# A change to a kernel

A Trainium2 kernel in raw Bass. Each change is traced through the code before it is run; then its result is given, and at the end why.

## The inputs

From the reference program:

~~~python
D_MODEL = 1024
BATCH = 1
SEQ = 512
DEPTH = 1
HEAD_DIM = 64
MIX_WIDTH = D_MODEL
A_WIDTH = D_MODEL // 4
A_HEADS = A_WIDTH // HEAD_DIM
A_DK = HEAD_DIM
A_DV = HEAD_DIM
B_WIDTH = D_MODEL // 2
B_BLOCKS = B_WIDTH // HEAD_DIM
B_CONV = 4
LRU_C = 8.0
C_WIDTH = MIX_WIDTH - A_WIDTH - B_WIDTH
C_HEADS = C_WIDTH // HEAD_DIM
C_DV = HEAD_DIM
C_DK = C_DV // 2
C_GATE_RANK = 16
C_GATE_NORM = 16.0
CHUNK = 64
D_FF = 2688
FFN_CONV = 3
EPS = 1e-6
F_FLOOR = 1e-20
IN_SIZES = (A_HEADS * A_DK, A_HEADS * A_DK, A_HEADS * A_DV, A_HEADS * A_DV,
            B_WIDTH, B_WIDTH,
            C_HEADS * C_DK, C_HEADS * C_DK, C_WIDTH, C_WIDTH, C_GATE_RANK)
IN_SPLITS = tuple(int(s) for s in np.cumsum(IN_SIZES)[:-1])
IN_COLS = int(sum(IN_SIZES))
DEPTH_2 = 2
Q_BLOCK = 128
N_MIXERS = 2
DIFF_HEADS = 8
DIFF_HEAD_DIM = D_MODEL // (2 * DIFF_HEADS)
SB_HEADS = 16
SB_HEAD_DIM = D_MODEL // SB_HEADS
N_GROUPS = 4
EXPERTS_PER_GROUP = 8
N_EXPERTS = N_GROUPS * EXPERTS_PER_GROUP
def setup_inputs(seed=0):
    out = dict(first_inputs(seed))
    for name, value in second_inputs(seed + 1).items():
        if name != "x":
            out[name + "_2"] = value
    return out
def setup_inputs(seed=0):
    import zlib
    import numpy as np
    out = dict(_drawn_inputs(seed))
    spreads = {}
    factors = {'rg_b_a': 4.77,
     'rg_b_x': 3.14,
     'gla_b_gate': 3.288,
     'gla_norm': 2.746,
     'norm1_g_2': 4.777,
     'norm2_g_2': 3.682,
     'diff_lambda_q2_2': 4.326,
     'diff_lambda_k2_2': 8.0,
     'diff_subln_g_2': 6.368,
     'router_group_b_2': 6.657,
     'router_expert_b_2': 7.187,
     'final_norm_g_2': 2.954}
    for name, (base, spread) in spreads.items():
        noise = np.random.default_rng([zlib.crc32(name.encode()), seed]).standard_normal(out[name].shape)
        drawn = base * np.exp(spread * noise) if base else spread * noise
        out[name] = jnp.asarray(drawn.astype(out[name].dtype))
    for name, factor in factors.items():
        out[name] = (out[name] * factor).astype(out[name].dtype)
    return out
~~~

## The kernel

This version passes the check below. Parts that the changes do not touch are left out, as marked.

~~~python
from contextlib import ExitStack, contextmanager
import concourse.bass as bass
from concourse import mybir
ALU = mybir.AluOpType
ACT = mybir.ActivationFunctionType
AX_X = mybir.AxisListType.X
F32 = mybir.dt.float32
I32 = mybir.dt.int32
U8 = mybir.dt.uint8
P = 128
T = 512
TT = T // P
D = 1024
KD = D // P
EPS = 1e-6
SUBLN_EPS = 1e-5
HEAD = 64
# ... lines 18 to 31 left out
GROUPS, PER_GROUP = 4, 8
E = GROUPS * PER_GROUP
HID = 512
KH = HID // P
BLOCK = 64
# ... lines 37 to 47 left out
class Chain:
    def __init__(self, eng, sem):
        self.eng, self.sem, self.n = eng, sem, 0
# ... lines 51 to 54 left out
    def after(self, n):
        self.eng.wait_ge(self.sem, n)
# ... lines 57 to 65 left out
class Stream:
    def __init__(self, kit, landed, count):
        self.kit, self.landed, self.pieces, self.count, self.at = kit, landed, [], list(count), []
        self.slots, self.slot, self.before, self.held = list(range(RING)), [], [], {}
    def rotate(self, *slots):
        self.slots = list(slots)
# ... lines 72 to 85 left out
    def view(self, n, chunks=KD, cols=512):
# ... lines 87 to 89 left out
    def wait(self, eng, n):
        eng.wait_ge(self.landed[self.slot[n]], self.at[n])
    def load(self, sp, n):
        before = self.before[n]
        if before:
            sp.wait_ge(self.kit.used[before.group][before.used], before.used_at)
        for dst, src in self.pieces[n].loads:
            sp.dma_start(dst, src).then_inc(self.landed[self.slot[n]], 16)
class Norm:
    def __init__(self, k, sems, counts, i, xn, apart):
        self.sems, self.counts, self.i, self.xn = sems, counts, i, xn
        self.banks = lambda tt: (k.ps[:, tt, :], k.ps[:, TT + tt, :]) if apart else (k.ps[:, 2 * tt, :], k.ps[:, 2 * tt + 1, :])
        self.ss, self.vr, self.rt, self.rstd = k.ss, k.vr, k.rt, k.rstd
    def after(self, eng, name, n):
        eng.wait_ge(self.sems[name], self.i * self.counts[name] + n)
NORM_COUNTS = {"sq": TT, "var": TT, "root": TT, "rstd_set": TT, "xn": TT, "turned": TT, "hT_act": TT, "hT_dve": TT}
ROW_NORM_COUNTS = {"sq": TT, "var": TT, "root": TT, "rstd_set": TT, "normed": TT}
def squares_scalar(act, k, s, tt, x_ready):
    x_ready(act, tt)
    col = slice(tt, tt + 1)
    act.activation(s.xn[:, tt, :], k.x[:, tt, :], ACT.Square, accum_out=s.ss[:, col]).then_inc(s.sems["sq"], 1)
    s.after(act, "var", tt + 1)
    act.activation(s.rt[:, col], s.vr[:, col], ACT.Sqrt).then_inc(s.sems["root"], 1)
def var_vector(dve, s, tt):
    col = slice(tt, tt + 1)
    s.after(dve, "sq", tt + 1)
    dve.tensor_scalar(s.vr[:, col], s.ss[:, col], 1.0 / D, EPS, ALU.mult, ALU.add).then_inc(s.sems["var"], 1)
def root_vector(dve, s, tt):
    col = slice(tt, tt + 1)
    s.after(dve, "root", tt + 1)
    dve.reciprocal(s.rstd[:, col], s.rt[:, col]).then_inc(s.sems["rstd_set"], 1)
    s.after(dve, "rstd_set", tt + 1)
# ... lines 122 to 124 left out
def scaled_vector(dve, k, s, tt):
    rstd_vector(dve, s, tt)
    dve.tensor_scalar(s.xn[:, tt, :], k.x[:, tt, :], s.rstd[:, tt:tt + 1], None, ALU.mult).then_inc(s.sems["xn"], 1)
def turn_tensor(pe, k, s, tt):
# ... lines 129 to 131 left out
        mm = pe.transpose(bank[:, c % 4 * P:(c % 4 + 1) * P], s.xn[:, tt, c::KD], k.ident[:, :])
    mm.then_inc(s.sems["turned"], 1)
def turned_scalar(act, k, s, tt):
    s.after(act, "turned", tt + 1)
    for c in range(4, KD):
        ins = act.activation(k.hT[:, c, tt * P:(tt + 1) * P], s.banks(tt)[1][:, (c - 4) * P:(c - 3) * P], ACT.Identity,
                             bias=s.shift(c), scale=s.gain(c))
    ins.then_inc(s.sems["hT_act"], 1)
def turned_vector(dve, k, s, tt):
# ... lines 141 to 144 left out
    ins.then_inc(s.sems["hT_dve"], 1)
def hT_ready(eng, s, tiles=TT):
# ... lines 147 to 151 left out
def gained_vector(dve, k, s, tt, gain):
    dve.scalar_tensor_tensor(out=k.x[:, tt, :], in0=k.x[:, tt, :], scalar=s.rstd[:, tt:tt + 1], in1=gain,
                             op0=ALU.mult, op1=ALU.mult).then_inc(s.sems["normed"], 1)
def features(pe, out, w, cols, x, chunks=KD):
    for c in range(chunks):
        mm = pe.matmul(out, w[:, c, cols], x[:, c, :], start=(c == 0), stop=(c == chunks - 1))
    return mm
def tokens(pe, out, x, tt, w, chunks=KD):
    for c in range(chunks):
        mm = pe.matmul(out, x[:, c, tt * P:(tt + 1) * P], w[:, c, :], start=(c == 0), stop=(c == chunks - 1))
# ... lines 162 to 175 left out
def job_order():
# ... lines 177 to 179 left out
    for n, (j, pieces) in enumerate(STEPS):
        gates = step_gates(n)
# ... lines 182 to 215 left out
def preps_for(unit):
    t, kind, i, _ = unit
# ... lines 218 to 238 left out
def first_block_tensor(pe, k):
# ... lines 240 to 308 left out
    def out_pair(tile, pair):
# ... lines 310 to 316 left out
        for c in range(TT):
            head = 2 * t if t < 2 else 2 * pair
            col = c % 2 * 256 + head * HEAD
# ... lines 320 to 348 left out
    for tt in range(TT):
# ... lines 350 to 377 left out
    for n, (j, pieces) in enumerate(STEPS):
        gates = step_gates(n)
# ... lines 380 to 408 left out
    for tt in range(TT):
# ... lines 410 to 412 left out
        for tt in range(TT):
# ... lines 414 to 418 left out
    for tt in range(TT):
# ... lines 420 to 423 left out
def first_block_scalar(act, k):
# ... lines 425 to 469 left out
    def head_norm(ready, m):
# ... lines 471 to 473 left out
        act.activation(k.onorm[:, :, :].rearrange("p t c -> p (t c)"), k.ps[:, 2:4, :].rearrange("p b c -> p (b c)"), ACT.Square).then_inc(s.osq, 1)
        act.wait_ge(s.ovar, m + 1)
        act.activation(k.hrt[:, m, :], k.hvar[:, m, :], ACT.Sqrt).then_inc(s.oroot, 1)
# ... lines 477 to 479 left out
    act.activation(k.sp_e[:, :], k.sp_e[:, :], ACT.Exp, scale=-1.0).then_inc(s.par_act, 1)
# ... lines 481 to 498 left out
    def decay_gate():
# ... lines 500 to 502 left out
        act.activation(k.f2c, k.f2c, ACT.Exp, scale=-1.0).then_inc(s.par_act, 1)
        act.wait_ge(s.par_act, 6)
        act.activation(k.f2c, k.f2c, ACT.Ln, bias=k.one_col, scale=1.0).then_inc(s.ln_ready, 1)
    def decays(tiles):
        act.wait_ge(s.par_pool, 1)
        for t in tiles:
            act.activation(k.th(t), k.ga[:, t, :], ACT.Tanh, scale=k.sp8[:, t:t + 1]).then_inc(s.B_tanh, 1)
            act.wait_ge(s.B_tanh, t + 1)
            act.activation(k.ga[:, t, :], k.ga[:, t, :], ACT.Exp, scale=k.sp8n[:, t:t + 1]).then_inc(s.B_a, 1)
    def roots(tiles):
        for t in tiles:
            act.wait_ge(s.B_square, t + 1)
            act.activation(k.th(t), k.th(t), ACT.Sqrt).then_inc(s.B_sqrt, 1)
    empty(18)
    for n, (j, _) in enumerate(STEPS):
# ... lines 518 to 547 left out
def first_block_vector(dve, k, ch):
# ... lines 549 to 613 left out
    def empty(t, kind, i=0, pair=0):
# ... lines 615 to 624 left out
        elif kind == "state":
# ... lines 626 to 628 left out
            for c in range(TT - 1):
                for h in range(tile.heads):
                    own = slice(h * HEAD, (h + 1) * HEAD)
                    r = tile.rows(h)
                    src = (a[r, c * P + h * HEAD:c * P + (h + 1) * HEAD] if t < 2 else
# ... lines 634 to 720 left out
    def head_sums(m):
        dve.wait_ge(s.osq, m + 1)
        sq = k.onorm[:, :, :].rearrange("p t (h d) -> p (t h) d", d=HEAD)
        ch.link(dve.tensor_reduce(k.hss[:, m, :], sq, AX_X, ALU.add))
        dve.tensor_scalar(k.hvar[:, m, :], k.hss[:, m, :], 1.0 / HEAD, EPS, ALU.mult, ALU.add).then_inc(s.ovar, 1)
    def head_scale(m, v, normed):
        dve.wait_ge(s.oroot, m + 1)
        sq = k.onorm[:, :, :].rearrange("p t (h d) -> p (t h) d", d=HEAD)
# ... lines 729 to 732 left out
        dve.tensor_tensor(k.onorm[:, :, :], k.onorm[:, :, :], v[:, :, 256:512], ALU.mult).then_inc(normed, 1)
# ... lines 734 to 745 left out
    for tt in range(TT):
        dve.wait_ge(s.w_out_done, tt + 1)
        for half in range(2):
# ... lines 749 to 889 left out
def ffn_tensor(pe, k):
# ... lines 891 to 908 left out
    for group in range(GROUPS_FFN):
        base = 4 * (group % 2)
        weights = weights_of(k, group)
# ... lines 912 to 934 left out
    for step in range(DOWN_STEPS):
        group = GROUPS_FFN + step
        half, r, sub = step // 4, step // 2 % 2, step % 2
# ... lines 938 to 943 left out
        weights = weights_of(k, group)
# ... lines 945 to 973 left out
    for half in range(2):
# ... lines 975 to 977 left out
    for tt in range(TT):
# ... lines 979 to 984 left out
def ffn_scalar(act, k):
# ... lines 986 to 1007 left out
    for half in range(2):
# ... lines 1009 to 1011 left out
        act.copy(k.down_part, k.ps[:, 7 * half, :]).then_inc(s.ffn_first_out, 1)
def ffn_vector(dve, k, ch, a):
# ... lines 1014 to 1035 left out
    def convolve(n, g):
        if n >= 2:
            dve.wait_ge(s.ffn_gelu, n - 1)
        out, src = k.conv[:, (n - 1) % 2, :], k.gpad[:, (n - 1) % 2, :]
# ... lines 1040 to 1083 left out
        add = lambda x, y: dve.tensor_tensor(x, x, y, ALU.add)
# ... lines 1085 to 1110 left out
    dve.wait_ge(s.gain_landed, 16)
    for tt in range(TT):
# ... lines 1113 to 1117 left out
        dve.wait_ge(k.row_norm.sems["normed"], tt + 1)
# ... lines 1119 to 1173 left out
        mm = pe.matmul(value_bank(k, v, n)[:, tt * 256:(tt + 1) * 256], x[:, c, tt * P:(tt + 1) * P], w[:, c, :],
                       start=(tt == 0 and c == 0), stop=(c == 3), skip_group_check=True)
    return mm
def values_tensor(pe, k, a, tt, between=None):
# ... lines 1178 to 1187 left out
def values_late_tensor(pe, k, a, v, tiles, before=None, behind=None):
# ... lines 1189 to 1201 left out
        for tt in tiles:
# ... lines 1203 to 1211 left out
def groups_tensor(pe, k, a):
    inputs = activations(k)
    for g in range(len(a.groups)):
# ... lines 1215 to 1220 left out
        weights = {1: w11, 2: w21, 3: w22, 4: t4, 5: t1, 6: t2, 7: w12}
# ... lines 1222 to 1252 left out
def sb_qkv_tensor(pe, k, a, t, cb):
    def third_placed():
        pe.wait_ge(cb.x_ready, TT - 1)
# ... lines 1256 to 1258 left out
    values_tensor(pe, k, a, 0, lambda: pe.wait_ge(cb.x_ready, 2))
# ... lines 1260 to 1263 left out
    values_late_tensor(pe, k, a, 0, (0,), lambda: pe.wait_ge(cb.x_ready, TT), lambda: turn_tensor(pe, k, a.norm, TT - 1))
# ... lines 1265 to 1303 left out
def input_sum(dve, k, a, n, tt):
    low, high, own = slice(0, 4), slice(4, 8), slice(tt * P, (tt + 1) * P)
    first, last = own, slice((tt + 2) * P, (tt + 3) * P)
# ... lines 1307 to 1332 left out
def value_third_vector(dve, k, a, v, ch):
    _, x12, x21, x22 = value_parts(k, v)
# ... lines 1335 to 1395 left out
    for _ in range(n):
# ... lines 1397 to 1399 left out
        c, tt, half = n // 4, n // 2 % 2, n % 2
# ... lines 1401 to 1406 left out
        mm = pe.matmul(k.ps[:, 2 * tt + half, :], k.oT[:, c, tt * P:(tt + 1) * P],
                       a.stream.view(a.first_piece + 6 + half)[:, c, :], start=(c == 0), stop=(c == KD - 1))
# ... lines 1409 to 1412 left out
        for half in range(2):
            a.stream.wait(pe, a.first_piece + 6 + half)
    for tt in range(TT):
# ... lines 1416 to 1432 left out
def out_proj_vector(dve, k, a, m, gate, tmp):
    dve.wait_ge(a.gate_ready, 1)
    for tt in range(TT):
        dve.wait_ge(a.out, tt + 1)
        halves = [t.rearrange("p (h n) -> p h n", h=2) for t in (tmp, gate)]
        dve.tensor_tensor(halves[0], k.ps[:, 2 * tt:2 * tt + 2, :], halves[1], ALU.mult).then_inc(a.gated, 1)
        dve.wait_ge(a.gated, tt + 1)
        dve.tensor_tensor(k.x[:, tt, :], k.x[:, tt, :], tmp, ALU.add).then_inc(a.x_ready, 1)
        dve.wait_ge(a.x_ready, tt + 1)
# ... lines 1442 to 1445 left out
def out_proj_scalar(act, k, a, m):
    def x_ready(eng, tt):
        eng.wait_ge(a.x_ready, tt + 1)
    for tt in range(TT):
# ... lines 1450 to 1459 left out
def diff_tensor(pe, k, a):
# ... lines 1461 to 1469 left out
    def turn(i):
# ... lines 1471 to 1473 left out
        for kt in range(i % TT + 1):
            cols = slice(kt * P, (kt + 1) * P)
# ... lines 1476 to 1488 left out
        for tt in range(TT):
# ... lines 1490 to 1509 left out
def diff_scalar(act, k, a):
    def exps(i):
        h, qt = divmod(i, TT)
        kw = (qt + 1) * P
        if h >= 3 and qt == 0:
            act.wait_ge(a.var, h - 2)
        for m in range(2):
# ... lines 1517 to 1519 left out
            act.activation(buf, buf, ACT.Exp, bias=k.nmax[:, i % 4, m:m + 1], scale=-1.0, accum_out=total).then_inc(a.exped, 1)
# ... lines 1521 to 1526 left out
    def squares(h):
        act.wait_ge(a.valued, TT * h + TT)
        if h:
            act.wait_ge(a.var, h)
        act.activation(k.square, k.ps[:, 6 + h % 2, :], ACT.Square).then_inc(a.squared, 1)
    def head_out(h):
        act.wait_ge(a.head_turned, h + 1)
        act.activation(k.oT[:, h, :], k.ps[:, 6 + h % 2, :], ACT.Copy, scale=k.subln[:, 0:1]).then_inc(a.oT_out, 1)
# ... lines 1535 to 1543 left out
def diff_vector(dve, k, a, ch):
# ... lines 1545 to 1562 left out
    def variance(h):
        total, var, root = k.first_sum[:, h % 3, :], k.head_var, k.head_root
# ... lines 1565 to 1572 left out
        dve.tensor_scalar(root.bitcast(I32), var.bitcast(I32), -0.5, RSQRT_BITS, ALU.mult, ALU.add).then_inc(a.var, 1)
    def normed(h):
        dve.wait_ge(a.rooted, h + 1)
        if h:
            dve.wait_ge(a.head_turned, h)
        dve.tensor_tensor(k.hd.rearrange("p (t d) -> p t d", t=TT), k.ps[:, 6 + h % 2, :].rearrange("p (t d) -> p t d", t=TT),
                          k.head_root.unsqueeze(2).to_broadcast([P, TT, P]), ALU.mult).then_inc(a.head_normed, 1)
# ... lines 1580 to 1589 left out
def diff_gpsimd(pool, k, a):
    def newton(h):
        y, t, steps = k.head_root, k.head_step, 4 * NEWTON * h
        pool.wait_ge(a.var, h + 1)
# ... lines 1594 to 1621 left out
def sb_tensor(pe, k, a):
    def scores(p):
        for c, (c0, _, tiles) in enumerate(SB_CHUNKS):
# ... lines 1625 to 1654 left out
    def values(p):
# ... lines 1656 to 1659 left out
        for kt in range(TT):
            for h in range(2):
                col = (2 * p + h) * HEAD
# ... lines 1663 to 1686 left out
def sb_scalar(act, k, a):
# ... lines 1688 to 1690 left out
    for p in range(SB_PAIRS + 1):
        if p >= 3:
            out(p - 3)
        if p < SB_PAIRS:
# ... lines 1695 to 1700 left out
            act.activation(log, log, ACT.Exp, scale=-1.0).then_inc(a.steps, 1)
            act.wait_ge(a.steps, 2 * p + 2)
            for h in range(2):
                act.activation(log[:, h, :], log[:, h, :], ACT.Ln, bias=k.one_col, scale=1.0).then_inc(a.logged, 1)
# ... lines 1705 to 1754 left out
        sp, carry = k.log[h // 2 % 2][:, h % 2, :], k.carry[:, h % 4, :]
# ... lines 1756 to 1767 left out
        mm = pe.matmul(k.ps[:, 2 * tt, 0:36], k.hT[:, c, tt * P:(tt + 1) * P], k.rw[:, c, :], start=(c == 0), stop=(c == KD - 1))
# ... lines 1769 to 1773 left out
    for src in range(TT):
        mm = pe.matmul(rank[:, src + 1:TT + 1, :], k.ones[:, :], k.sel[:, src:src + 1, :].to_broadcast([P, TT - src, E]),
                       start=(src == 0), stop=(src == TT - 1), skip_group_check=True)
# ... lines 1777 to 1783 left out
        mm = pe.matmul(k.ps[:, 3, 0:2 * PAIRS], k.slot_hot[:, n, :], k.row_hot[:, n, :, :].rearrange("p v g -> p (v g)"),
                       start=(n == 0), stop=(n == 2 * TT - 1))
# ... lines 1786 to 1789 left out
        mm = pe.matmul(k.ps[:, 7, 0:PAIRS], k.slot_hot[:, n, :], k.weight_hot[:, n, :], start=(n == 0), stop=(n == 2 * TT - 1))
    mm.then_inc(m.tabled, 1)
    keep_clock(pe, k, 5, 6)
def router_vector(dve, k, m, ch):
# ... lines 1794 to 1836 left out
    for tt in range(TT):
# ... lines 1838 to 1857 left out
    for half in range(2):
# ... lines 1859 to 1881 left out
    dve.tensor_scalar(k.meta[0:1, 0:1], f("pairs_more")[0:1, 0:1], float(E // 2 - 1), None, ALU.add).then_inc(m.routed, 1)
# ... lines 1883 to 1889 left out
def last_pair(eng, k, m):
    eng.wait_ge(m.routed, 1)
    return eng.value_load(k.meta[0:1, 0:1], min_val=E // 2 - 1, max_val=PAIRS - 1)
def moe_places(k, pair):
    ring = [k.ring[:, slot, :] for slot in range(RING)]
    if pair == 1:
        return k.spare[0:2], [k.spare[2], ring[0]], ring[1:3]
    if pair == 2:
        return ring[3:5], [ring[5], k.spare[0]], k.spare[1:3]
    return ring[0:2], ring[2:4], ring[4:6]
def moe_sync(sp, k, m, a, t):
    def weights(source, dst, expert, landed):
        src = source[bass.ds(expert, 1), :, :].rearrange("a (p k) n -> p (a k n)", p=P)
        sp.dma_start(dst, src).then_inc(landed, 16)
    def half_weights(source, dst, expert, chunks, half, landed):
        n = SLOT_F // 2
        src = source[expert, :, :].rearrange("(p k) n -> p k n", k=chunks)[:, half * chunks // 2:(half + 1) * chunks // 2, :]
        sp.dma_start(dst[:, half * n:(half + 1) * n].rearrange("p (k n) -> p k n", k=chunks // 2), src).then_inc(landed, 16)
# ... lines 1908 to 1927 left out
    sp.wait_ge(a.x_ready, TT)
# ... lines 1929 to 1932 left out
    sp.wait_ge(t.y_stored, 16)
    up(1, 0, m.up1_landed)
    places = moe_places(k, 1)
    for half in range(2):
        if half:
            sp.wait_ge(m.gated, 2)
# ... lines 1939 to 1941 left out
        half_weights(m.w_down, places[2][0], 2, KH, half, m.down1_landed)
    sp.wait_ge(m.upped, 2)
    down(1, 1, m.down1_landed)
    gate(2, 0, m.gate_landed)
    sp.wait_ge(m.downed, 2)
    gate(2, 1, m.gate_landed)
    up(2, 0, m.up_landed)
    sp.wait_ge(m.gated, 3)
    up(2, 1, m.up_landed)
    down(2, 0, m.down_landed)
    sp.wait_ge(m.upped, 3)
    down(2, 1, m.down_landed)
    gate(3, 0, m.gate1_landed)
    sp.wait_ge(m.downed, 3)
    gate(3, 1, m.gate1_landed)
    up(3, 0, m.up1_landed)
    sp.wait_ge(m.gated, 4)
    up(3, 1, m.up1_landed)
    down(3, 0, m.down1_landed)
    sp.wait_ge(m.upped, 4)
    down(3, 1, m.down1_landed)
    def later(i, gate_landed, up_landed, down_landed):
        experts = [sp.value_load(k.meta[0:1, bass.ds(i * 2 + 1 + b, 1)], min_val=0, max_val=E - 1) for b in range(2)]
        gates, ups, downs = moe_places(k, 0)
        sp.wait_ge(m.gated, i + 1)
        for b in range(2):
            weights(m.w_gate, gates[b], experts[b], gate_landed)
        sp.wait_ge(m.upped, i + 1)
        for b in range(2):
            weights(m.w_up, ups[b], experts[b], up_landed)
        sp.wait_ge(m.downed, i + 1)
        for b in range(2):
            weights(m.w_down, downs[b], experts[b], down_landed)
# ... lines 1975 to 1982 stand in the diff
def moe_tensor(pe, k, m, t):
    halves = (slice(0, BLOCK), slice(BLOCK, P))
    def hidden(i, pair, gate_landed, up_landed, first=False):
        places = moe_places(k, pair)
        pe.wait_ge(m.x_landed, i * 16 + 16)
        for c in range(KD):
            mm = pe.transpose(k.ps[:, c // 4, c % 4 * P:(c % 4 + 1) * P], k.xg[:, c::KD], k.ident[:, :])
        mm.then_inc(m.x_turned, 1)
        pe.wait_ge(m.xT_act, i + 1)
        pe.wait_ge(m.xT_dve, i + 1)
        pe.wait_ge(m.hidden, i + 1)
        for kind, (landed, done) in enumerate(((gate_landed, m.gated), (up_landed, m.upped))):
            pe.wait_ge(*landed)
            for c in range(KD):
                for b, slots in enumerate(halves):
                    w = places[kind][b].rearrange("p (k n) -> p k n", k=KD)
                    mm = pe.matmul(k.ps[slots, 2 + kind, :], k.xT[:, c, slots], w[:, c, :],
# ... lines 2000 to 2004 left out
        for c in range(KH):
            mm = pe.transpose(k.ps[:, 4, c * P:(c + 1) * P], k.hid[:, c::KH], k.ident[:, :])
# ... lines 2007 to 2009 left out
    def results(pair, landed):
        pe.wait_ge(*landed)
        for half in range(2):
            mm = down_half(pe, k, moe_places(k, pair)[2], half)
        mm.then_inc(m.downed, 1)
    for opened in (m.x_turned, m.gated, m.upped, m.downed, m.h_turned):
        pe.sem_inc(opened, 1)
    for pair in range(4):
        gate_landed, up_landed, down_landed = ((m.gate_landed, m.up_landed, m.down_landed),
# ... lines 2019 to 2023 left out
    last = last_pair(pe, k, m)
# ... lines 2025 to 2030 left out
        for b, slots in enumerate((slice(0, BLOCK), slice(BLOCK, P))):
# ... lines 2032 to 2035 left out
def moe_scalar(act, k, m):
    def pair(i):
        act.wait_ge(m.x_turned, i + 2)
        act.wait_ge(m.upped, i + 1)
        for c in range(KD // 2):
            ins = act.activation(k.xT[:, c, :], k.ps[:, 0, c * P:(c + 1) * P], ACT.Identity,
                                 bias=m.norm.shift(c), scale=m.norm.gain(c))
        ins.then_inc(m.xT_act, 1)
        act.wait_ge(m.gated, i + 2)
# ... lines 2045 to 2047 left out
        act.copy(k.hTt[:, :, :].rearrange("p c s -> p (c s)"), k.ps[:, 4, :]).then_inc(m.hT_out, 1)
    pair(0)
    pair(1)
    last = last_pair(act, k, m)
# ... lines 2052 to 2054 left out
def moe_vector(dve, k, m, a, t, ch):
    def hidden(i):
        dve.wait_ge(m.x_turned, i + 2)
        dve.wait_ge(m.upped, i + 1)
# ... lines 2059 to 2062 left out
        dve.wait_ge(m.upped, i + 2)
# ... lines 2064 to 2066 left out
    def results(i):
        dve.wait_ge(m.downed, i + 2)
        dve.wait_ge(t.y_stored, i * 16 + 16)
        dve.tensor_tensor(k.ys[:, :], k.ps[:, 5:7, :].rearrange("p b c -> p (b c)"), k.gate_m[:, :], ALU.mult).then_inc(m.y_dve, 1)
# ... lines 2071 to 2077 left out
    last = last_pair(dve, k, m)
    with dve.Fori(0, last - 2) as i:
        hidden(i + 2)
        results(i + 2)
    hidden(last)
    last_slots_vector(dve, k, m, ch, last, t.whole)
def last_slots_vector(dve, k, m, ch, last, whole):
    ch.mark(dve.tensor_copy(k.last_weight, k.slot_weight[:, bass.ds(last, 1)]))
    for tt in range(TT):
        done = ch.mark(dve.tensor_scalar(k.last_token[:, tt:tt + 1], k.slot_token[:, bass.ds(last, 1)], -float(tt * P), None, ALU.add))
    dve.wait_ge(m.hidden, last + 2)
    ch.after(done)
    for tt in range(TT):
        done = ch.mark(dve.tensor_scalar(k.last_hot[:, tt, :], k.count_up, k.last_token[:, tt:tt + 1], k.last_weight,
                                         ALU.is_equal, ALU.mult))
    for n, tt in enumerate(whole):
        for c in range(2):
            weight = k.weights[:, c * TT + tt:c * TT + tt + 1]
            done = ch.mark(dve.tensor_scalar(k.last_diag[:, 2 * n + c, :], k.ident[:, :], weight, None, ALU.mult))
    ch.after(done)
def last_results_tensor(pe, k, t, cb):
    pe.wait_ge(t.down_landed, 32)
# ... lines 2100 to 2105 stand in the diff
        pe.wait_ge(t.loaded[tt], 16)
    for half in range(2):
        cols = slice(half * 512, (half + 1) * 512)
        out = k.ps[:, bank + half, :]
        mm = pe.matmul(out, k.last_hot[:, tt, :], k.ys[:, cols], start=True, stop=not whole)
        for c in range(2 * whole):
            mm = pe.matmul(out, k.last_diag[:, 2 * t.whole.index(tt) + c, :], k.yg[:, 2 * tt + c, cols], start=False, stop=(c == 1))
    mm.then_inc(cb.placed, 1)
def combine_vector(dve, k, t, cb, tt, choices=(0, 1)):
    dve.wait_ge(t.loaded[tt], 16)
    for c in choices:
        dve.scalar_tensor_tensor(out=k.x[:, tt, :], in0=k.yg[:, 2 * tt + c, :], scalar=k.weights[:, c * TT + tt:c * TT + tt + 1],
                                 in1=k.x[:, tt, :], op0=ALU.mult, op1=ALU.add).then_inc(cb.combined, 1)
        dve.wait_ge(cb.combined, 2 * tt + c + 1)
def last_results_vector(dve, k, cb, half):
    dve.wait_ge(cb.halves, half + 1)
    cols = slice(half * 512, (half + 1) * 512)
    dve.tensor_tensor(k.ys[:, cols], k.ps[:, 5 + half, :], k.gate_m[:, cols], ALU.mult).then_inc(cb.ys_set, 1)
def placed_vector(dve, k, cb, tt, bank):
    dve.wait_ge(cb.placed, tt + 1)
    halves = k.x[:, tt, :].rearrange("p (h n) -> p h n", h=2)
    dve.tensor_tensor(halves, k.ps[:, bank:bank + 2, :], halves, ALU.add).then_inc(cb.x_ready, 1)
    dve.wait_ge(cb.x_ready, tt + 1)
def table_constants_gpsimd(pool, k, m):
    it = k.table_i
# ... lines 2131 to 2139 left out
def moe_gpsimd(pool, k, m, t):
    for tt in range(TT):
        m.norm.after(pool, "xn", tt + 1)
        pool.dma_start(k.x_rows[tt * P:(tt + 1) * P, :], k.xn[:, tt, :])\
            .then_inc(m.rows_stored if tt + 1 < TT else t.y_stored, 16)
    pool.memset(k.xg, 0.0).then_inc(m.xg_clear, 1)
def moe_rows_gpsimd(pool, k, w, m, a, t, l):
# ... lines 2147 to 2149 left out
    def scatter():
        rows = bass.IndirectOffsetOnAxis(ap=k.index_y, axis=0)
        pool.indirect_dma_start(t.y_rows, rows, k.ys, None, bounds_check=2 * T - 1, oob_is_err=False).then_inc(t.y_stored, 16)
    pool.wait_ge(m.rows_stored, 16 * (TT - 1))
    pool.wait_ge(t.y_stored, 16)
# ... lines 2155 to 2158 left out
    if l == 1:
        gain = w["final_norm_g"].rearrange("(a d) -> a d", a=1).to_broadcast([P, D])
        pool.dma_start(k.gain_2, gain).then_inc(a.gain_landed, 16)
    pool.wait_ge(a.gate_landed, 32 * 2)
    pool.tensor_tensor(k.gate_m, k.gate_m, k.gate_m_b, ALU.add).then_inc(a.gate_ready, 1)
    last = last_pair(pool, k, m)
    with pool.Fori(0, last) as i:
        pool.wait_ge(m.x_turned, i + 2)
        pool.tensor_copy(k.index_x, k.index[:, bass.ds(i + 1, 1)]).then_inc(m.xg_clear, 1)
# ... lines 2168 to 2172 left out
        pool.tensor_copy(k.index_y, k.index[:, bass.ds(i + PAIRS, 1)]).then_inc(m.y_indexed, 1)
# ... lines 2174 to 2193 left out
    for i, half in enumerate(LEVELS):
# ... lines 2195 to 2203 left out
    it = k.iota_i
# ... lines 2205 to 2210 left out
def parameters_vector(dve, k):
    s = k.s
    dve.wait_ge(s.rows_turned, 1)
    dve.tensor_copy(k.cols[:, :], k.ps[:, 7, 0:PARAMS]).then_inc(s.cols_ready, 1)
# ... lines 2215 to 2224 left out
def lambda_vector(dve, k):
# ... lines 2226 to 2231 left out
    dve.tensor_scalar(k.subln[:, :], k.col("subln", 0), 1.0 - LAMBDA_INIT, None, ALU.mult).then_inc(s.lam_steps, 1)
# ... lines 2233 to 2240 left out
def modulation_gpsimd(pool, k):
# ... lines 2242 to 2250 left out
    for l in range(2):
        for i, v in enumerate((0, 1, 3, 4)):
            pool.dma_start(k.mod[:, l, i, :], k.mod_rows[l, v, :].rearrange("(p k) -> p k", p=P)).then_inc(s.mod_landed, 16)
            pool.dma_start(k.modb[:, l, i, :], k.ada_b[l, v * D:(v + 1) * D].rearrange("(p k) -> p k", p=P)).then_inc(s.mod_landed, 16)
# ... lines 2255 to 2277 left out
def gate_row_loads(pool, k, a, l, v, out, tmp):
    pool.dma_start(out, k.mod_rows[l, v:v + 1, :].to_broadcast([P, D])).then_inc(a.gate_landed, 16)
    pool.dma_start(tmp, k.ada_b[l:l + 1, v * D:(v + 1) * D].to_broadcast([P, D])).then_inc(a.gate_landed, 16)
# ... lines 2281 to 2299 left out
    k.ps = ctx.enter_context(nc.psum_tensor("ps", [P, 8, 512], F32))
# ... lines 2301 to 2310 left out
    k.ident, k.ones, k.before = sb("ident", [P, P]), sb("ones", [P, P]), sb("before", [P, P])
    k.masks = sb("masks", [P, N_LEVELS, P], U8)
    k.cols = sb("cols", [P, PARAMS])
    k.col = lambda name, i: k.cols[:, PARAM_AT[name] + i:PARAM_AT[name] + i + 1]
# ... lines 2315 to 2321 left out
    k.ss, k.vr, k.rt, k.rstd = (sb(n, [P, TT]) for n in ("ss", "vr", "rt", "rstd"))
    k.meta = sb("meta", [1, 2 + MAX_BLOCKS], I32)
    k.xn_first, k.xn, k.xn_late = at(10764, TT, D), at(0, TT, D), at(10752, TT, D)
# ... lines 2325 to 2351 left out
    k.gain_1, k.zero, k.first_product, k.down_part = at(14852, D), at(15876, 512), at(17080, HALF_T), at(11780, T)
# ... lines 2353 to 2387 left out
    k.slot_token, k.slot_weight, k.last_token, k.last_weight = at(keep + 50, PAIRS), at(keep + 74, PAIRS), at(keep + 98, TT), at(keep + 102, 1)
    assert keep + 103 <= 17792
    k.last_hot, k.last_diag = at(10240, TT, P), at(9216, 4, P)
    k.xg, k.xT, k.sg, k.hid, k.hTt, k.ys = (at(8192, D), at(9216, KD, P), at(10240, HID), at(10752, HID), at(11264, KH, P),
                                            at(11776, D))
# ... lines 2393 to 2404 left out
    k.weights = route_at["weights"]
    route_at["w1"], route_at["w2"] = (k.weights[:, c * TT:(c + 1) * TT].rearrange("p (t a) -> p t a", a=1) for c in range(2))
    k.rw, k.rb = at(17792, KD, 36), at(18080, 36)
    k.gate_m, k.gate_m_b = at(off, D), at(off + D, D)
    off += 2 * D
    assert off + D <= 17336, off
    k.gain_2 = at(off, D)
    k.yg = at(0, 2 * TT, D)
def semaphores(nc, prefix, names):
    return [nc.alloc_semaphore(name=prefix + n) for n in names.split()]
@contextmanager
def part(nc):
    before = nc.snapshot_sems()
# ... lines 2418 to 2421 left out
def norm_group(nc, k, where, homes, rows):
    norm, row = ({name: nc.alloc_semaphore(name=where + prefix + name) for name in counts} if n else {}
# ... lines 2424 to 2426 left out
def piece(st, src, c0, n, at=0, width=512, chunks=KD):
    view = st.view(len(st.pieces), chunks, width)
    return view[:, :, at:at + n], src[:, :, c0:c0 + n]
def plan_first_block(k, w):
# ... lines 2431 to 2455 left out
    for half in (1, 0):
# ... lines 2457 to 2462 left out
    for group in range(0, GROUPS_FFN, 2):
        src = (gate, value)[group // 2 % 2]
# ... lines 2465 to 2467 left out
    for i, (half, r) in enumerate(DOWN_ORDER):
# ... lines 2469 to 2476 left out
    for half in range(2):
        st.add([piece(st, rows_tiled(w_out), half * 512, 512)], a, "out", TT)
def first_semaphores(nc, k):
    s = k.s = Kit()
    (s.constants, s.VA_gated, s.pool_chain, s.dve_chain,
# ... lines 2482 to 2488 left out
     s.dist_steps) = semaphores(
# ... lines 2490 to 2502 left out
    s.osq, s.ovar, s.oroot = semaphores(nc, "", "osq ovar oroot")
    return s
def layer_semaphores(nc, k, w, l, norm1, norm2):
# ... lines 2506 to 2508 left out
    a.piece_at = {n: i for i, (n, _) in enumerate(QKV_PIECES[("diff", "sb")[l]])}
    a.stream, a.first_piece = (k.stream1, k.stream2)[l], (k.diff_piece, 0)[l]
    (a.proj, a.proj_act, a.out, a.gated, a.x_ready, a.gate_landed, a.gate_ready, a.scored, a.valued,
     a.exped, a.oT_out) = semaphores(
        nc, f"attention{l}_", """proj proj_act out gated x_ready gate_landed gate_ready scored valued exped oT_out""")
    if l == 0:
        (a.biased, a.weighed, a.turned, a.turned_out, a.squared, a.var, a.newton, a.rooted, a.head_normed, a.head_turned) = semaphores(
            nc, "diff_", """biased weighed turned turned_out squared var newton rooted head_normed head_turned""")
    else:
        (a.steps, a.logged, a.softplus, a.summed, a.later_ready, a.gain_landed, a.masked, a.added, a.carried) = semaphores(
            nc, "sb_", """steps logged softplus summed later_ready gain_landed masked added carried""")
# ... lines 2520 to 2525 left out
    else:
        a.prod, a.first_out, a.evac, a.sums, a.mixed = semaphores(nc, "sb_", "prod first_out evac sums mixed")
        a.prod_at = a.first_at = a.evac_at = a.sums_at = a.mixed_at = 0
    k.used[("diff", "sb")[l]] = {"proj": a.proj, "out": a.out, "evac": a.evac}
    (m.router_landed, m.logits, m.diffs, m.exps, m.chosen, m.ranked, m.routed, m.rows_stored, m.x_landed,
     m.x_turned, m.xT_act, m.xT_dve, m.gate_landed, m.up_landed, m.down_landed, m.gated, m.upped, m.downed, m.hidden,
     m.silu, m.h_turned, m.hT_out, m.y_dve, m.xg_clear, m.y_indexed, m.table_ready, m.hot, m.tabled, m.indexed,
     m.gate1_landed, m.up1_landed, m.down1_landed, m.half_gated) = semaphores(
        nc, f"moe{l}_", """router_landed logits diffs exps chosen ranked routed rows_stored x_landed x_turned xT_act
        xT_dve gate_landed up_landed down_landed gated upped downed hidden silu h_turned hT_out y_dve
        xg_clear y_indexed table_ready hot tabled indexed
        gate1_landed up1_landed down1_landed half_gated""")
    m.w_gate, m.w_up, m.w_down = (w[n][l] for n in ("expert_w_gate", "expert_w_up", "expert_w_down"))
    a.norm, m.norm = norm1, norm2
    for v, n in enumerate((norm1, norm2)):
        n.gain = lambda c, v=v: k.mod[:, l, 2 * v + 1, c:c + 1]
# ... lines 2542 to 2554 stand in the diff
        diff_gpsimd(pool, k, a)
    else:
        pool.memset(k.minus_ones, -1.0)
        pool.memset(k.far, 0.0).then_inc(a.later_ready, 1)
        pool.wait_ge(a.later_ready, 1)
        pool.affine_select(out=k.far, in_=k.far, compare_op=ALU.is_gt, fill=-F_FAR, base=0,
                           pattern=[[1, P]], channel_multiplier=-1)
        pool.affine_select(out=k.minus_later, in_=k.minus_ones, compare_op=ALU.is_ge, fill=0.0, base=0,
                           pattern=[[-1, P]], channel_multiplier=1).then_inc(a.later_ready, 1)
# ... lines 2564 to 2566 left out
    t = k.tails[l]
# ... lines 2568 to 2570 left out
def router_loads(sp, k, w, m, l):
# ... lines 2572 to 2574 left out
    sp.dma_start(k.rb[:, GROUPS:36], w["router_expert_b"][l:l + 1].rearrange("a g e -> a (g e)").to_broadcast([P, E]))\
        .then_inc(m.router_landed, 16)
def small_loads(sp, k, w):
    s = k.s
    for i, name in enumerate(("q1", "k1", "q2", "k2")):
# ... lines 2580 to 2584 left out
    for l in range(2):
        for i, name in enumerate(("norm1_g", "norm2_g")):
            sp.dma_start(k.gains[:, 2 + 2 * l + i, :], w[name][l].rearrange("(p k) -> p k", p=P)).then_inc(s.gains_landed, 16)
def first_part(nc, k, w):
# ... lines 2589 to 2593 left out
    def x_landed(eng, tt):
        eng.wait_ge(s.x_landed[tt], 16)
    def x1(eng, tt):
        eng.wait_ge(s.x1_ready, 2 * tt + 2)
    def x2(eng, tt):
        eng.wait_ge(s.x2_ready, tt + 1)
    def x2_normed(eng, tt):
        eng.wait_ge(k.row_norm.sems["normed"], tt + 1)
    with nc.Block() as block:
        @block.sync
        def _(sp):
# ... lines 2605 to 2620 left out
        def _(pool):
# ... lines 2622 to 2627 left out
            pool.dma_start(k.gain_1, w["norm_final"].rearrange("(a d) -> a d", a=1).to_broadcast([P, D])).then_inc(s.gain_landed, 16)
# ... lines 2629 to 2638 left out
        def _(act):
# ... lines 2640 to 2675 left out
        def _(pe):
# ... lines 2677 to 2684 left out
        def _(dve):
# ... lines 2686 to 2711 left out
            out_proj_vector(dve, k, a, m, k.gate_diff, k.tmp_diff)
            router_vector(dve, k, m, ch)
            moe_vector(dve, k, m, a, k.tails[0], ch)
def second_part(nc, k, w, out):
    first, last = (combine_semaphores(nc, l) for l in range(2))
    tail_semaphores(k.tails[1], 1, lambda name: nc.alloc_semaphore(name=name))
    chain, stored = semaphores(nc, "second_", "dve_chain stored")
    (norm1, norm2), (final,) = norm_group(nc, k, "second_", ((k.xn, False), (k.xn, False)), 1)
    norm1.banks = lambda tt: (k.ps[:, 6, :], k.ps[:, 7, :])
# ... lines 2721 to 2728 stand in the diff
            for n in range(8):
                a.stream.load(sp, n)
            router_loads(sp, k, w, m, 1)
            moe_sync(sp, k, m, a, k.tails[1])
            for tt in range(TT):
                final.after(sp, "normed", tt + 1)
                sp.dma_start(out[0, tt * P:(tt + 1) * P, :], k.x[:, tt, :]).then_inc(stored, 16)
            sp.wait_ge(stored, 16 * TT)
        @block.gpsimd
        def _(pool):
            attention_gpsimd(pool, k, w, a, m, 1)
        @block.scalar
        def _(act):
            act.preload_act_table(ACT.Sqrt)
            for tt in range(TT):
                squares_scalar(act, k, norm1, tt, x_ready)
                if tt == 2:
                    qkv_scalar(act, k, a)
                turned_scalar(act, k, norm1, tt)
            groups_scalar(act, k, a)
            act.preload_act_table_set("natural_log_exp_and_others")
            sb_scalar(act, k, a)
            out_proj_scalar(act, k, a, m)
# ... lines 2752 to 2759 stand in the diff
            last_results_tensor(pe, k, t, first)
            for tt in range(2):
                placed_tensor(pe, k, t, first, tt, 2 * tt)
            sb_qkv_tensor(pe, k, a, t, first)
            pe.wait_ge(a.later_ready, 2)
            sb_tensor(pe, k, a)
# ... lines 2766 to 2774 stand in the diff
            t = k.tails[0]
            combine_vector(dve, k, t, first, 0)
            last_results_vector(dve, k, first, 0)
            combine_vector(dve, k, t, first, 1, (0,))
            last_results_vector(dve, k, first, 1)
            combine_vector(dve, k, t, first, 1, (1,))
            for tt in range(TT):
                placed_vector(dve, k, first, tt, (0, 2, 4, 4)[tt])
                if tt in (1, 2):
# ... lines 2784 to 2795 left out
                        input_sum(dve, k, a, n, 0)
                if tt + 2 < TT:
                    combine_vector(dve, k, t, first, tt + 2)
            for n in range(4):
                input_sum(dve, k, a, n, 1)
            values_vector(dve, k, a, ch)
            groups_vector(dve, k, a, ch)
            dve.wait_ge(a.later_ready, 2)
            sb_vector(dve, k, a)
# ... lines 2805 to 2825 stand in the diff
        place(k, nc, ctx)
        k.mod_parts = nc.dram_tensor("modulation_parts", [4, ADA_PIECES * 512], F32).ap()
        k.mod_dram = nc.dram_tensor("modulation", [1, ADA_PIECES * 512], F32).ap()
        k.mod_rows = k.mod_dram.rearrange("a (l v n) -> (a l) v n", l=2, v=6)
        k.x_rows = nc.dram_tensor("token_rows", [T, D], F32).ap()
        k.tails = [Kit(), Kit()]
        for l, t in enumerate(k.tails):
            t.y_rows = nc.dram_tensor(f"output_rows{l}", [2 * T, D], F32).ap()
        tail_semaphores(k.tails[0], 0, lambda name: ctx.enter_context(nc.semaphore(name)))
        k.ada_b, k.rg_w_a, k.rg_w_x = w["ada_b"], w["rg_w_a"], w["rg_w_x"]
# ... lines 2836 to 2842 left out
        k.stream2 = Stream(k, k.stream1.landed, k.stream1.count)
# ... lines 2844 to 2885 left out
~~~

## The check

Each version is built for the chip and then run in the instruction-level simulator with its race detector on. The run must end, and the outputs must be finite and agree with the reference within bounds. A version can fail by a data race, a semaphore race, a deadlock, NaN or inf, wrong values, a read of memory that it has not written, or a refusal by the build. The simulator fills memory that was never written with NaN and refuses most reads of bytes that still belong to an earlier tile. The race detector takes semaphore waits and drains, with what follows from them, as order. Queue order serves between TensorE's matmuls and transposes, except in the row-tile case below; on another engine it does not order a compute instruction's write after an earlier compute instruction's read, whatever the distance. It also counts as data races, when nothing orders them, two engines on one PSUM bank and 32-partition quadrant, reads included; two matmuls from different row tiles of one tiling mode into one bank and quadrant; and two Pool instructions in which different Q7 cores both read or both write the same 16 partitions, the cores being counted from each operand's start partition. A wait on an engine's compute instruction covers its earlier compute instructions. Most reads of SBUF or PSUM bytes last written under another tensor's name are refused, padding included.

## Change 1, to the kernel above

~~~diff
--- before.py
+++ after.py
@@ -1975,8 +1975,30 @@
     last = last_pair(sp, k, m)
     with sp.Fori(0, last - 4) as i:
         later(i + 4, m.gate_landed, m.up_landed, m.down_landed)
-    later(last, m.gate1_landed, m.up1_landed, t.down_landed)
+    if not t.by_halves:
+        later(last, m.gate1_landed, m.up1_landed, t.down_landed)
+        sp.wait_ge(t.y_stored, last * 16 + 16)
+        load_results(sp, k, t)
+        return
+    experts = [sp.value_load(k.meta[0:1, bass.ds(last * 2 + 1 + b, 1)], min_val=0, max_val=E - 1) for b in range(2)]
+    gates, ups, downs = moe_places(k, 0)
+    def down_part(chunks, cols):
+        for b in range(2):
+            src = m.w_down[bass.ds(experts[b], 1), :, :].rearrange("a (p k) n -> p (a k) n", p=P)[:, chunks, cols]
+            sp.dma_start(downs[b].rearrange("p (k n) -> p k n", k=KH)[:, chunks, cols], src).then_inc(t.down_landed, 16)
+    sp.wait_ge(m.gated, last + 1)
+    for b in range(2):
+        weights(m.w_gate, gates[b], experts[b], m.gate1_landed)
+    sp.wait_ge(m.upped, last + 1)
+    for b in range(2):
+        weights(m.w_up, ups[b], experts[b], m.up1_landed)
+    sp.wait_ge(m.downed, last + 1)
+    down_part(slice(0, KH), slice(0, 512))
     sp.wait_ge(t.y_stored, last * 16 + 16)
+    load_results(sp, k, t)
+    down_part(slice(0, KH // 2), slice(512, D))
+    down_part(slice(KH // 2, KH), slice(512, D))
+def load_results(sp, k, t):
     for tt in range(TT):
         src = t.y_rows.rearrange("(c t p) d -> p t c d", c=2, t=TT)[:, tt, :, :]
         sp.dma_start(k.yg[:, 2 * tt:2 * tt + 2, :], src).then_inc(t.loaded[tt], 16)
@@ -2100,6 +2122,76 @@
     for half in range(2):
         down_half(pe, k, moe_places(k, 0)[2], half).then_inc(cb.halves, 1)
     pe.wait_ge(cb.ys_set, 2)
+FINAL_BANKS = (5, 7)
+def final_results_tensor(pe, k, t, cb):
+    def down_part(half, chunks):
+        for c in chunks:
+            for b, slots in enumerate((slice(0, BLOCK), slice(BLOCK, P))):
+                w = moe_places(k, 0)[2][b].rearrange("p (k n) -> p k n", k=KH)
+                mm = pe.matmul(k.ps[slots, FINAL_BANKS[half], :], k.hTt[:, c, slots], w[:, c, half * 512:(half + 1) * 512],
+                               start=(c == 0), stop=(c == KH - 1))
+        return mm
+    def place_half(tt, half):
+        mm = pe.matmul(k.ps[:, 2 * tt + half, :], k.last_hot[:, tt, :], k.ys[:, half * 512:(half + 1) * 512], start=True, stop=True)
+        mm.then_inc(cb.placed_right if half else cb.placed, 1)
+    pe.wait_ge(t.down_landed, 32)
+    down_part(0, range(KH)).then_inc(cb.halves, 1)
+    pe.wait_ge(cb.ys_set, 1)
+    for tt in range(TT):
+        place_half(tt, 0)
+    pe.wait_ge(t.down_landed, 64)
+    down_part(1, range(KH // 2))
+    pe.wait_ge(t.down_landed, 96)
+    down_part(1, range(KH // 2, KH)).then_inc(cb.halves, 1)
+    pe.wait_ge(cb.ys_set, 2)
+    for tt in range(TT):
+        place_half(tt, 1)
+def final_half_vector(dve, k, cb, tt, half):
+    dve.wait_ge(cb.placed_right if half else cb.placed, tt + 1)
+    cols = slice(half * 512, (half + 1) * 512)
+    dve.tensor_tensor(k.x[:, tt, cols], k.ps[:, 2 * tt + half, :], k.x[:, tt, cols], ALU.add)\
+        .then_inc(cb.right_ready if half else cb.left_ready, 1)
+def final_ys_vector(dve, k, cb, half):
+    dve.wait_ge(cb.halves, half + 1)
+    cols = slice(half * 512, (half + 1) * 512)
+    dve.tensor_tensor(k.ys[:, cols], k.ps[:, FINAL_BANKS[half], :], k.gate_m[:, cols], ALU.mult).then_inc(cb.ys_set, 1)
+def final_vector(dve, k, t, cb, a, final):
+    def normed(tt):
+        root_vector(dve, final, tt)
+        dve.wait_ge(cb.right_ready, tt + 1)
+        gained_vector(dve, k, final, tt, k.gain_2)
+    combine_vector(dve, k, t, cb, 0)
+    combine_vector(dve, k, t, cb, 1, (0,))
+    final_ys_vector(dve, k, cb, 0)
+    combine_vector(dve, k, t, cb, 1, (1,))
+    final_half_vector(dve, k, cb, 0, 0)
+    combine_vector(dve, k, t, cb, 2)
+    final_half_vector(dve, k, cb, 1, 0)
+    final_half_vector(dve, k, cb, 2, 0)
+    combine_vector(dve, k, t, cb, 3)
+    final_half_vector(dve, k, cb, 3, 0)
+    final_ys_vector(dve, k, cb, 1)
+    dve.wait_ge(cb.left_squared, TT)
+    dve.tensor_scalar(k.vr[:, 0:TT], k.last_token, 1.0 / D, EPS, ALU.mult, ALU.add).then_inc(final.sems["var"], 1)
+    dve.wait_ge(a.gain_landed, 16)
+    for tt in range(TT):
+        final_half_vector(dve, k, cb, tt, 1)
+        if tt:
+            normed(tt - 1)
+    normed(TT - 1)
+def final_scalar(act, k, cb, final):
+    for tt in range(TT):
+        act.wait_ge(cb.left_ready, tt + 1)
+        act.activation(final.xn[:, tt, 0:512], k.x[:, tt, 0:512], ACT.Square, accum_out=k.last_token[:, tt:tt + 1])\
+            .then_inc(cb.left_squared, 1)
+    for tt in range(TT):
+        col = slice(tt, tt + 1)
+        act.wait_ge(cb.right_ready, tt + 1)
+        act.activation(final.xn[:, tt, 512:D], k.x[:, tt, 512:D], ACT.Square, accum_out=k.ss[:, col]).then_inc(final.sems["sq"], 1)
+        if tt == 0:
+            final.after(act, "var", 1)
+        final.after(act, "sq", tt + 1)
+        act.activation(k.rt[:, col], k.ss[:, col], ACT.Sqrt, bias=k.vr[:, col], scale=1.0 / D).then_inc(final.sems["root"], 1)
 def placed_tensor(pe, k, t, cb, tt, bank):
     whole = tt in t.whole
     if whole:
@@ -2542,13 +2634,16 @@
         n.shift = lambda c, v=v: k.mod[:, l, 2 * v, c:c + 1]
     return a, m
 def tail_semaphores(t, l, new):
-    t.whole = (TT - 2, TT - 1) if l else ()
+    t.whole, t.by_halves = (), l == 1
     t.y_stored, t.down_landed = new(f"tail{l}_y_stored"), new(f"tail{l}_down_landed")
     t.loaded = [new(f"tail{l}_loaded{tt}") for tt in range(TT)]
 def combine_semaphores(nc, l):
     cb = Kit()
     cb.halves, cb.ys_set, cb.placed, cb.combined, cb.x_ready = semaphores(
         nc, f"combine{l}_", "halves ys_set placed combined x_ready")
+    if l:
+        cb.placed_right, cb.left_ready, cb.right_ready, cb.left_squared = semaphores(
+            nc, f"combine{l}_", "placed_right left_ready right_ready left_squared")
     return cb
 def attention_gpsimd(pool, k, w, a, m, l):
     if l == 0:
@@ -2721,8 +2816,6 @@
     a, m = layer_semaphores(nc, k, w, 1, norm1, norm2)
     def x_ready(eng, tt):
         eng.wait_ge(first.x_ready, tt + 1)
-    def x_last(eng, tt):
-        eng.wait_ge(last.x_ready, tt + 1)
     with nc.Block() as block:
         @block.sync
         def _(sp):
@@ -2752,8 +2845,7 @@
             router_scalar(act, k, m)
             moe_scalar(act, k, m)
             act.preload_act_table(ACT.Sqrt)
-            for tt in range(TT):
-                squares_scalar(act, k, final, tt, x_last)
+            final_scalar(act, k, last, final)
         @block.tensor
         def _(pe):
             t = k.tails[0]
@@ -2766,9 +2858,7 @@
             out_proj_tensor(pe, k, a, m, begun=2)
             router_tensor(pe, k, m)
             moe_tensor(pe, k, m, k.tails[1])
-            last_results_tensor(pe, k, k.tails[1], last)
-            for tt in range(TT):
-                placed_tensor(pe, k, k.tails[1], last, tt, 2 * tt)
+            final_results_tensor(pe, k, k.tails[1], last)
         @block.vector
         def _(dve):
             ch = Chain(dve, chain)
@@ -2805,21 +2895,7 @@
             out_proj_vector(dve, k, a, m, k.gate_sb, k.tmp_sb)
             router_vector(dve, k, m, ch)
             moe_vector(dve, k, m, a, k.tails[1], ch)
-            t = k.tails[1]
-            combine_vector(dve, k, t, last, 0)
-            last_results_vector(dve, k, last, 0)
-            combine_vector(dve, k, t, last, 1, (0,))
-            last_results_vector(dve, k, last, 1)
-            combine_vector(dve, k, t, last, 1, (1,))
-            placed_vector(dve, k, last, 0, 0)
-            placed_vector(dve, k, last, 1, 2)
-            dve.wait_ge(a.gain_landed, 16)
-            for tt in range(TT):
-                var_vector(dve, final, tt)
-                if tt + 2 < TT:
-                    placed_vector(dve, k, last, tt + 2, 2 * tt + 4)
-                root_vector(dve, final, tt)
-                gained_vector(dve, k, final, tt, k.gain_2)
+            final_vector(dve, k, k.tails[1], last, a, final)
 def two_block_kernel(nc, w, out):
     with ExitStack() as ctx:
         k = Kit()
~~~

### Trace

1. The hunks, in order.
- `moe_sync`: with `t.by_halves` the last pair's down weights load in three parts of two DMAs, all on `t.down_landed`; `load_results` moves between parts one and two.
- New `final_results_tensor`, `final_half_vector`, `final_ys_vector`, `final_vector`, `final_scalar`: banks 0 to 7, `FINAL_BANKS = (5, 7)`, `k.ys`, `k.x`, `k.last_token`, `k.vr`, `k.ss`, `k.rt`, `final.xn`.
- `tail_semaphores`: `t.whole` is empty, `by_halves` holds for layer 1. `combine_semaphores`: four new semaphores.
- `second_part`: `x_last` goes; ScalarE, TensorE and VectorE call the new functions.

2. Layer 0. With `by_halves` false, the branch issues the old `later`, the old wait on `t.y_stored` and the old loads. `t.whole` was already `()` for layer 0. Nothing changes there.

3. The DMA shapes. `downs[b]` viewed as `p k n` with `KH = 4` is [128, 4, 1024]. The source `a (p k) n -> p (a k) n` of one expert's [512, 1024] is also [128, 4, 1024], with the row order of `weights`. Part one covers chunks 0:4, columns 0:512; part two chunks 0:2, columns 512:1024; part three chunks 2:4, columns 512:1024. Every element is written once. `sp.wait_ge(m.downed, last + 1)` precedes all three and frees ring slots 4 and 5.

4. The count on `t.down_landed` of layer 1. It is a fresh semaphore, and each `dma_start` adds 16.
- Part one: A0, A1, total 32.
- Part two: B0, B1, total 64.
- Part three: C0, C1, total 96.

TensorE waits for 32, 64 and 96. The totals agree, so no wait hangs. In the passing code two DMAs fed it and `pe.wait_ge(t.down_landed, 32)` was the full count.

5. Can 64 be met by the wrong increments? The last lines of `moe_sync` are `down_part(slice(0, KH // 2), slice(512, D))` and `down_part(slice(KH // 2, KH), slice(512, D))`, with no wait between them. B0, B1, C0 and C1 are in flight together. The Trainium skill, "DMA: Bandwidth & Descriptors", states that each engine posts its own +1, that completion is not FIFO per issuing engine, and that a wait on a semaphore shared by DMAs in flight can pass on the later DMA's early completions. So A0, A1, C0, C1 make 64 as well as A0, A1, B0, B1, and so do mixtures of partial counts. After `pe.wait_ge(t.down_landed, 64)`, `down_part(1, range(KH // 2))` reads the bytes of B0 and B1. The wait is ambiguous on every run, whatever `last` is.

6. Can 32 be met likewise? Between part one and part two SP waits only at `sp.wait_ge(t.y_stored, last * 16 + 16)`, which counts the row store and the scatters of earlier pairs, not A0 and A1. No printed line makes SP wait for `t.down_landed` to reach 32. So B0 may increment before A1 has finished, and A0 plus B0 also gives 32. This is the first TensorE wait of the new code, and it is a semaphore race. Only the wait for 96 is a full count.

7. PSUM banks. The left down half writes bank 5, VectorE reads it after `cb.halves` 1 and raises `cb.ys_set`. `place_half(tt, 0)` follows `pe.wait_ge(cb.ys_set, 1)` and writes banks 0, 2, 4, 6. The earlier readers are covered:
- Bank 6, read by `results`: earlier on VectorE than the `ys_set` instruction, and a wait on that instruction covers them.
- Bank 2, ScalarE's gate read, and bank 4, the `hT_out` copy: the waits of `hidden` stand in left-out lines, as they did for the old placement into the same banks.

The right down half writes bank 7 while VectorE reads 0, 2, 4, 6, which are different banks. `place_half(tt, 1)` writes 1, 3, 5, 7 after `cb.ys_set` 2, whose instruction is the read of bank 7 and follows the read of bank 5. VectorE reads each placed bank after `cb.placed` or `cb.placed_right` reaches `tt + 1`. The two `slots` halves are column tiles in different quadrants. The earlier readers of bank 7 after `m.tabled` are left out.

8. `k.yg = at(0, 2 * TT, D)` against `final.xn`. Is the square's scratch output inside `k.yg`? `k.yg` spans floats 0 to 8191, tile `tt` at 2048·tt. The line of `norm_group` that gives `final` its `xn` is left out. If it is `k.xn = at(0, TT, D)`, the left square of tile `tt` writes from 1024·tt: tile 0 inside `yg` tile 0, tile 1 at 1024 in tile 0, tiles 2 and 3 in tile 1. Each follows `cb.left_ready` at `tt + 1`, and the combines of tiles 0 and 1 precede `final_half_vector(dve, k, cb, 0, 0)`. That placement is safe.

9. `k.last_token` as accumulator. Its last read is in `last_slots_vector`, which ends with `ch.after(done)`; ScalarE writes it after `cb.left_ready`, later on VectorE. VectorE reads it after `dve.wait_ge(cb.left_squared, TT)`. The shapes agree at [128, 4].

10. The norm arithmetic. `vr` holds left/D + EPS; ScalarE forms sqrt(`ss`/D + `vr`), the full mean square plus EPS. `final.after(act, "var", 1)` orders the read of `vr`, `final.after(act, "sq", tt + 1)` the read of `ss`. `var` now rises once; `final` is the only row norm of this part, so its base is taken to be 0. `root` and `rstd_set` count 1 to 4.

11. `k.x` on VectorE. `combine_vector` waits on `cb.combined` at `2 * tt + c + 1`: 1, 2, 3, 4, up to 8, in code order. Each left add follows its tile's combine. `gained_vector` rewrites the whole tile after `root` at `tt + 1`, which covers both squares, after `cb.right_ready`, and after `left_squared` 4, which implies the left adds. SP stores after `normed`.

12. Deadlock. VectorE needs `t.loaded` and `cb.halves` 1; SP issues the loads after `t.y_stored`, which does not depend on the new code. `cb.halves` 2 needs parts two and three, issued with no further wait. `normed(tt - 1)` needs `root`, which needs `right_ready` at `tt` and `var`, both already raised. No cycle forms. Four more semaphores are allocated; the total cannot be formed from the printed lines.

13. Weighing. Banks, values and counts close on printed waits, apart from the left-out lines named in steps 7, 8 and 10. The fault lies in `t.down_landed`: the waits for 32 and 64 are partial counts of a semaphore fed by six DMAs that nothing orders among themselves. The stale read of the down weights would be a data race, but it comes after the ambiguous wait and follows from it. The version is expected to fail with a semaphore race on `t.down_landed`, at the wait for 32 or, at the latest, the wait for 64.

Verdict before the run: it fails with a semaphore race (chance of passing: 6 in 100).

### Result

The version failed with a semaphore race.

~~~text
SemaphoreRace: PE (I-10017) waits for semaphore $127 tail1_down_landed >= 32, which can be met by SP (I-7917) (incremented it to 16), SP (I-7918) (incremented it to 32) and also by SP (I-7918) (incremented it to 32), SP (I-7932) (incremented it to 48): on hardware the wait may pass after either.
~~~

## Trying a fix

Step 6 found it: the message's pairs 7917 with 7918 and 7918 with 7932 are A0 with A1 and A1 with B0, both reaching 32 on `tail1_down_landed`. Step 5's wait for 64 is alike. Each part needs its own semaphore; SP waits would serialize the parts.

~~~diff
--- before.py
+++ after.py
@@ -1983,8 +1983,8 @@
     experts = [sp.value_load(k.meta[0:1, bass.ds(last * 2 + 1 + b, 1)], min_val=0, max_val=E - 1) for b in range(2)]
     gates, ups, downs = moe_places(k, 0)
-    def down_part(chunks, cols):
+    def down_part(chunks, cols, landed):
         for b in range(2):
             src = m.w_down[bass.ds(experts[b], 1), :, :].rearrange("a (p k) n -> p (a k) n", p=P)[:, chunks, cols]
-            sp.dma_start(downs[b].rearrange("p (k n) -> p k n", k=KH)[:, chunks, cols], src).then_inc(t.down_landed, 16)
+            sp.dma_start(downs[b].rearrange("p (k n) -> p k n", k=KH)[:, chunks, cols], src).then_inc(landed, 16)
     sp.wait_ge(m.gated, last + 1)
     for b in range(2):
@@ -1994,9 +1994,9 @@
         weights(m.w_up, ups[b], experts[b], m.up1_landed)
     sp.wait_ge(m.downed, last + 1)
-    down_part(slice(0, KH), slice(0, 512))
+    down_part(slice(0, KH), slice(0, 512), t.down_landed)
     sp.wait_ge(t.y_stored, last * 16 + 16)
     load_results(sp, k, t)
-    down_part(slice(0, KH // 2), slice(512, D))
-    down_part(slice(KH // 2, KH), slice(512, D))
+    down_part(slice(0, KH // 2), slice(512, D), t.right_landed[0])
+    down_part(slice(KH // 2, KH), slice(512, D), t.right_landed[1])
 def load_results(sp, k, t):
     for tt in range(TT):
@@ -2140,7 +2140,7 @@
     for tt in range(TT):
         place_half(tt, 0)
-    pe.wait_ge(t.down_landed, 64)
+    pe.wait_ge(t.right_landed[0], 32)
     down_part(1, range(KH // 2))
-    pe.wait_ge(t.down_landed, 96)
+    pe.wait_ge(t.right_landed[1], 32)
     down_part(1, range(KH // 2, KH)).then_inc(cb.halves, 1)
     pe.wait_ge(cb.ys_set, 2)
@@ -2638,4 +2638,6 @@
     t.y_stored, t.down_landed = new(f"tail{l}_y_stored"), new(f"tail{l}_down_landed")
     t.loaded = [new(f"tail{l}_loaded{tt}") for tt in range(TT)]
+    if t.by_halves:
+        t.right_landed = [new(f"tail{l}_right_landed{n}") for n in range(2)]
 def combine_semaphores(nc, l):
     cb = Kit()
~~~

Each of the three semaphores is fed by exactly two DMAs of 16, so every wait for 32 is a full count that no other transfer can meet. Two more semaphores are allocated in layer 1; the total rests on left-out lines but likely fits. A data race that the first fault hid, for instance through the unseen home of `final.xn`, remains possible. The printed orders of banks, `k.ys` and `k.x` close, so passing is likely. Chance of passing: 84 in 100.

The patched version passed the check.

The run confirms that with one semaphore per part each wait for 32 is a full count of two DMAs, and that the six allocated in `tail_semaphores` become eight for layer 1 without a refusal. This cures the fault and gives up no overlap or part of the change. The match of instruction numbers to A0, A1 and B0 is likely, not printed; the patched version was not run on a chip.

## Why change 1 failed

The rule comes from the Trainium skill, "DMA: Bandwidth & Descriptors": completion is not FIFO per issuing engine, so a later DMA's increments can fill a wait meant for an earlier one. The page reports stale data on trn2 from this pattern, so a chip would be at risk too. Before the change only the two DMAs of `later` fed the semaphore of this tail, and 32 was the full count, as it still is for layer 0.

The trace in hindsight. Step 6 decided it, and holds on recount.

The wait for 64 of step 5 does not appear in the message, which names only the wait for 32; the patched version replaces it along with the wait for 96. Steps 7, 8 and 10 rested on left-out lines for banks 2, 4 and 7, `final.xn` and the base of `var`, and step 12 left the semaphore total open. The patched version keeps that code and adds two semaphores, so its pass settles these doubts for the check only.

To carry over. When a load is split into parts that a consumer awaits one by one, list every DMA that increments the semaphore and check that each waited value is the full count of all DMAs that can be in flight. A partial count is safe only if the increments that it leaves out are ordered after the wait itself, or after the increments that it counts, for example because the issuing engine waits for the earlier part to land before it issues the next.
